# A change to a kernel

A Trainium2 kernel in Tile. Each change is traced through the code before it is run; then its result is given, and at the end why.

## The inputs

From the reference program:

~~~python
D_MODEL = 1024
BATCH = 1
SEQ = 256
DEPTH = 2
DEC_BATCH = 1
DEC_SEQ = 1024
PAST_LEN = 512
GRID_W = 64
MIX_W = D_MODEL
ATT_W = MIX_W // 2
SSM_W = MIX_W - ATT_W
N_HEADS = 4
D_V = ATT_W // N_HEADS
D_SUB = D_V // 2
ROPE_AXIS = D_SUB // 2
ROPE_THETA = 10000.0
Q_BLOCK = 128
SSM_CH = 16
SSM_GROUPS = SSM_W // SSM_CH
SSM_P = 64
D_FF = 2 * D_MODEL
CONV_W = 3
N_MOD = 6
EPS = 1e-6
kernel_name = 'hybrid_diffattn_s5_dit_step'
~~~

The reference program's inputs, by name, type and shape:

~~~text
x_prompt: float32 [1, 256, 1024]
x_sample: float32 [1, 1024, 1024]
cache_k: float32 [1, 2, 512, 4, 2, 64]
cache_v: float32 [1, 2, 512, 4, 128]
state_ssm: float32 [1, 2, 2, 32, 64, 2]
c: float32 [1, 1024]
c_ctx: float32 [1024]
w_mod: float32 [2, 1024, 6144]
b_mod: float32 [2, 6144]
g_norm1: float32 [2, 1024]
w_in: float32 [2, 1024, 2048]
q_norm: float32 [2, 64]
k_norm: float32 [2, 64]
lambda_q1: float32 [2, 64]
lambda_k1: float32 [2, 64]
lambda_q2: float32 [2, 64]
lambda_k2: float32 [2, 64]
subln_g: float32 [2, 128]
ssm_lambda_re: float32 [2, 2, 32, 64]
ssm_lambda_im: float32 [2, 2, 32, 64]
ssm_log_step: float32 [2, 2, 32]
ssm_b_re: float32 [2, 2, 32, 64, 16]
ssm_b_im: float32 [2, 2, 32, 64, 16]
ssm_c_re: float32 [2, 2, 32, 16, 64]
ssm_c_im: float32 [2, 2, 32, 16, 64]
ssm_d: float32 [2, 512]
w_glu: float32 [2, 512, 512]
b_glu: float32 [2, 512]
w_out: float32 [2, 1024, 1024]
g_norm2: float32 [2, 1024]
w_up: float32 [2, 1024, 4096]
conv_w: float32 [2, 3, 4096]
conv_b: float32 [2, 4096]
w_down: float32 [2, 2048, 1024]
~~~

## The kernel

This version passes the check below. Parts that the changes do not touch are left out, as marked.

~~~python
import contextlib
import itertools
import math
from contextlib import ExitStack
import concourse.bass as bass
import concourse.tile as tile
from concourse import mybir
from concourse._compat import with_exitstack
from concourse.masks import make_identity
F32 = mybir.dt.float32
F32R = mybir.dt.float32r
I32 = mybir.dt.int32
AF = mybir.ActivationFunctionType
ALU = mybir.AluOpType
AX = mybir.AxisListType
PSUM = bass.MemoryType.PSUM
DRAM = bass.MemoryType.DRAM
P = 128
D = 1024
KT = 8
NL = 1024
NC = 256
N = NL + NC
CH = ((0, 512, 0), (512, 512, 0), (1024, 256, 1))
GR = ((1, 2), (0,))
GC = ((512, N), (0, 512))
DEPTH = 2
H = 4
FF = 2048
EPS = 1e-6
# ... lines 31 to 37 stand in the diff
        dst = TAPS[name]
        nc.sync.dma_start(dst, ap.bitcast(F32) if ap.dtype == F32R else ap)
def dram(ap, off, pat):
    return bass.AP(tensor=ap.tensor, offset=ap.offset + off, ap=pat)
def f32(ap):
    return ap.bitcast(F32)
class with_bufs:
    def __init__(self, pool, **bufs):
        self.pool, self.bufs = pool, bufs
    def tile(self, shape, dt, tag, name, bufs=None):
        return self.pool.tile(shape, dt, tag=tag, bufs=bufs or self.bufs[tag], name=name)
class Carve:
    def __init__(self, get, size):
        self.get, self.size, self.cur, self.used, self.tags = get, size, None, 0, {}
    def tile(self, shape, dt, tag, bufs, name):
        n = math.prod(shape[1:])
        if tag not in self.tags:
            if self.cur is None or self.used + n > self.size:
                self.cur, self.used = self.get(), 0
            self.tags[tag] = self.cur[:, self.used:self.used + n]
            self.used += n
        ap = self.tags[tag] if dt == F32 else self.tags[tag].bitcast(dt)
        dims = "abcd"[:len(shape) - 1]
        if len(dims) == 1:
            return ap
        return ap.rearrange(f"p ({' '.join(dims)}) -> p {' '.join(dims)}", **dict(zip(dims, shape[1:])))
class Kern:
    def __init__(self, ctx, tc, a):
        self.tc, self.nc, self.a = tc, tc.nc, a
        self.ctx = ctx
        pool = lambda name, bufs, **kw: ctx.enter_context(tc.tile_pool(name=name, bufs=bufs, **kw))
        self.cst = pool("cst", 1)
        self.dp = pool("dp", 1, space=DRAM)
        self.psp, self.ptags, self.alias = None, {}, {}
        self.wp = pool("wp", 8)
        self.ap_ = pool("ap", 16)
        self.nm = 0
    def name(self, s):
        self.nm += 1
        return f"{s}_{self.nm}"
    def psum(self, alias=None, **tags):
        st = ExitStack()
        old = self.psp, self.ptags, self.alias
        self.psp = st.enter_context(self.tc.tile_pool(name=self.name("ps"), bufs=1, space=PSUM, reuse_waits="tile"))
        self.ptags, self.alias = tags, alias or {}
        def restore():
            self.psp, self.ptags, self.alias = old
        st.callback(restore)
        return st
    def bank(self, s="b"):
        tag = self.alias.get(s, s if s in self.ptags else "b")
        return self.psp.tile([P, 512], F32, tag=tag, bufs=self.ptags[tag], name=self.name(s))
    def A(self, s, dt=F32, pool=None, tag="A", cols=N):
        return (pool or self.ap_).tile([P, cols], dt, tag=tag, name=self.name(s))
    def raw(self, s="raw"):
        return self.wp.tile([P, 1024], F32, tag="raw", bufs=3, name=self.name(s))
    def split(self, src, eng_hi="act", eng_lo="pool", n=1024):
        nc = self.nc
        hi = self.wp.tile([P, 1024], F32R, tag="w", name=self.name("wh"))
        lo = self.wp.tile([P, 1024], F32R, tag="w", name=self.name("wl"))
        if eng_hi == "act":
            nc.scalar.copy(hi[:, :n], src[:, :n])
        else:
            nc.vector.tensor_copy(hi[:, :n], src[:, :n])
        if eng_lo == "pool":
            nc.gpsimd.tensor_tensor(lo[:, :n], src[:, :n], f32(hi)[:, :n], op=ALU.subtract)
        else:
            nc.vector.tensor_tensor(lo[:, :n], src[:, :n], f32(hi)[:, :n], op=ALU.subtract)
        return hi, lo
# ... lines 107 to 120 left out
    def sincos(self, pool, sn, cs, ang, n, tag):
# ... lines 122 to 128 left out
        v.tensor_scalar(k, k, MAGIC, None, op0=ALU.subtract)
# ... lines 130 to 137 left out
        v.scalar_tensor_tensor(sn, sn, 1.0, r, op0=ALU.add, op1=ALU.mult)
        v.tensor_scalar(cs, z, -1.0 / 3628800, None, op0=ALU.mult)
        for c in (1.0 / 40320, -1.0 / 720, 1.0 / 24, -0.5):
            v.scalar_tensor_tensor(cs, cs, c, z, op0=ALU.add, op1=ALU.mult)
        v.tensor_scalar(cs, cs, 1.0, None, op0=ALU.add)
        for _ in range(2):
# ... lines 144 to 162 stand in the diff
        make_identity(nc, self.ident)
        self.ones = cst.tile([P, 1], F32, name="ones")
        nc.vector.memset(self.ones, 1.0)
        self.zero = cst.tile([P, 1], F32, name="zero")
        nc.vector.memset(self.zero, 0.0)
        self.mhalf = cst.tile([P, 1], F32, name="mhalf")
        nc.vector.memset(self.mhalf, -0.5)
    def setup(self):
        nc, a, cst = self.nc, self.a, self.cst
        t = self.A("vab")
# ... lines 173 to 178 left out
        for nm, r0, n in (("g_norm1", 0, 8), ("g_norm2", 8, 8), ("b_mod", 16, 48), ("b_glu", 64, 4), ("conv_b", 68, 32)):
            nc.sync.dma_start(va[r0:r0 + n], row(a[nm]))
        nc.sync.dma_start(vb[0:96], a["conv_w"].rearrange("l w (r c) -> (w r) l c", c=P))
        nc.sync.dma_start(vb[96:97], row(a["subln_g"]))
        pb = self.bank()
        for l in range(DEPTH):
            nc.tensor.transpose(pb[:, l * P:(l + 1) * P], va[:, l], self.ident)
            nc.tensor.transpose(pb[:, (2 + l) * P:(3 + l) * P], vb[:, l], self.ident)
        V = cst.tile([P, 4, P], F32, name="V")
        nc.vector.tensor_copy(V, pb.rearrange("p (a b) -> p a b", a=4))
        self.VA, self.VB = [V[:, 0], V[:, 1]], [V[:, 2], V[:, 3]]
        tiles = lambda nm, n: [cst.tile([P, n, 2], F32, name=f"{nm}{l}") for l in range(DEPTH)]
        self.mod, self.A1, self.A2 = tiles("mod", 48), tiles("A1_", 8), tiles("A2_", 8)
# ... lines 192 to 196 left out
    def lambdas(self):
        nc, a, cst = self.nc, self.a, self.cst
# ... lines 199 to 207 left out
        self.nlam = cst.tile([P, 2], F32, name="nlam")
        self.subg = cst.tile([P, 2], F32, name="subg")
# ... lines 210 to 214 left out
    def mods(self, l, rounds):
        nc = self.nc
        for r in rounds:
            pb = self.bank("mod")
# ... lines 219 to 248 left out
        ss, sq = self.cst.tile([P, 10], F32, name="ss"), self.A("sq")
        xs, xp = a["x_sample"], a["x_prompt"]
# ... lines 251 to 272 left out
            t = self.wp.tile([P, 1024], F32, tag="raw", bufs=3, name=self.name("yn"))
# ... lines 274 to 287 left out
    def norm(self, pool, x, gr, A, B, hh, hl, tags=("T",), r=None):
        nc, v = self.nc, self.nc.vector
        c0, c1 = GC[gr]
# ... lines 291 to 304 left out
        rb = []
# ... lines 306 to 325 left out
    def column_sums(self, sq):
        ms, n = self.bank("ms"), sq.shape[1] // P
        for i in range(n):
            self.nc.tensor.matmul(ms[:, i:i + 1], sq[:, i * P:(i + 1) * P], self.ones, start=True, stop=True)
        return ms[:, 0:n]
# ... lines 331 to 334 left out
    def mm(self, wh, wl, wcol, kts, rh, rl, banks, gr=None, first=True, last=True):
        nc = self.nc
        for gr in (0, 1) if gr is None else (gr,):
            for n, (wk, k) in enumerate(kts):
                for p, (w, r) in enumerate(((wh, rh), (wh, rl), (wl, rh))):
                    for j in GR[gr]:
                        c0, cw, _ = CH[j]
                        nc.tensor.matmul(banks[j][:, 0:cw], w[:, wcol(wk):wcol(wk) + P], r[k][:, c0:c0 + cw],
                                         start=first and n == 0 and p == 0, stop=last and n == len(kts) - 1 and p == 2)
# ... lines 344 to 351 left out
        for _ in norm:
# ... lines 353 to 358 left out
    def wtile(self, w, col, kts=KT, row=0):
        t = self.raw()
        self.last_w = self.nc.sync.dma_start(t.rearrange("p (k c) -> p k c", k=kts),
                               w[row:row + kts * P, col:col + 1024 // kts].rearrange("(k p) c -> p k c", p=P))
        return t
# ... lines 364 to 456 left out
    def s5_setup(self, dst, tmp):
# ... lines 458 to 465 left out
        pb = self.bank("s5t")
        idm = self.ident[0:M, 0:M]
        st = ld[0:M, 256:512].rearrange("r (p e) -> r p e", e=2)
        for i, src in enumerate((ld[0:M, 0:128], ld[0:M, 128:256], st[:, :, 0], st[:, :, 1])):
# ... lines 470 to 473 left out
        for l, S in enumerate(dst):
# ... lines 475 to 530 left out
        for l, S in enumerate(dst):
# ... lines 532 to 553 left out
            Y, X = S["Y"], S["X"]
# ... lines 555 to 571 left out
        S, tiles = {}, []
# ... lines 573 to 583 left out
    def s5(self, pool, l, S, u_d, y_d, kt_d, new_ssm):
# ... lines 585 to 590 left out
        LE, LW, Bb, X, Y, mu, h0, h0s = (S[k] for k in ("LE", "LW", "Bb", "X", "Y", "mu", "h0", "h0s"))
# ... lines 592 to 684 left out
        def states(pr, E, WT, TP, U, tb, dec):
            Z, Q = t("Z", (2, 2, 160), 1), t("Q", (2, 2, 160), 1)
# ... lines 687 to 721 left out
            nc.scalar.copy(Hs[:, :, 1, 32], h0s[:, 1, gp])
            return Hs
        def outputs(pr, Hs, E, WT, TP, U, tb, dec):
            py = self.bank("y")
            for j in range(2):
                o = slice(j * 160, (j + 1) * 160)
# ... lines 728 to 731 left out
            nc.scalar.copy(ys, py[:, 0:320].rearrange("p (j c) -> p j c", j=2))
            for j in range(2):
                o = (2 * pr + j) * 16 * N
                nc.sync.dma_start(dram(y_d, o, [[128, 8], [N, 16], [1, 128]]), ys[:, j, 0:128])
                nc.sync.dma_start(dram(y_d, o + NL, [[32, 8], [N, 16], [1, 32]]), ys[:, j, 128:160])
        p = kernels(0, *prep(0))
        yield
        for pr in range(16):
            Hs = states(pr, *p)
            yield
            nxt = prep(pr + 1) if pr < 15 else None
            yield
            outputs(pr, Hs, *p)
            yield
            if nxt:
# ... lines 747 to 753 stand in the diff
            zm = self.A("z")
            nc.sync.dma_start(zm[:, 0:NL].rearrange("p (t c) -> p t c", t=8), dram(y_d, m * P * N + 896, [[N, P], [-128, 8], [1, 128]]))
            nc.sync.dma_start(zm[:, NL:N].rearrange("p (t c) -> p t c", t=8), dram(y_d, m * P * N + NL + 224, [[N, P], [-32, 8], [1, 32]]))
            nc.scalar.activation(zm, zm, AF.Gelu_apprx_tanh)
            h, lo = self.A("zh", F32R), self.A("zl", F32R)
            v.tensor_copy(h, zm)
            v.tensor_tensor(lo, zm, f32(h), op=ALU.subtract)
            z.append(zm)
            zh.append(h)
            zl.append(lo)
            yield
# ... lines 765 to 830 stand in the diff
                 "v": lambda h: a["cache_v"][0, l, :, h].rearrange("(i p) d -> p i d", p=P)}
        def load(src, n):
            t = pool.tile([P, 512], F32, tag="nat", bufs=3, name=self.name("nat"))
            nc.sync.dma_start(t[:, 0:n * P].rearrange("p (i c) -> p i c", c=P), src)
            return t
        def tr(t, n):
# ... lines 837 to 859 stand in the diff
            g.tensor_tensor(r2[0:64, o], x[64:128], f32(r2)[64:128, o], op=ALU.subtract)
        class Head:
# ... lines 862 to 868 stand in the diff
            s.VX = pool.tile([P, 512], F32, tag="vx", bufs=2, name=self.name("vx"))
            qt = lambda n: self.wp.tile([P, 1024], F32R, tag="w", name=self.name(n))
# ... lines 871 to 1012 stand in the diff
        nc, v = self.nc, self.nc.vector
        w = [self.VB[l][:, i * 32 + m:i * 32 + m + 1] for i in range(3)]
        for j, (c0, cw, s) in enumerate(CH):
            nc.scalar.activation(z[:, c0:c0 + cw], b[j][:, 0:cw], AF.Identity, bias=self.VA[l][:, 68 + m:69 + m], scale=w[1])
        def add(o0, n, bk, i0, wt):
            v.scalar_tensor_tensor(z[:, o0:o0 + n], b[bk][:, i0:i0 + n], wt, z[:, o0:o0 + n], op0=ALU.mult, op1=ALU.add)
# ... lines 1019 to 1030 left out
    def ffn(self, pool, l, x, hh, hl, norm, after):
        nc, v = self.nc, self.nc.vector
        def make(m):
            return self.split(self.wtile(self.a["w_up"][l], m * P)) + ({},)
        def use(m, st, gr):
            wh, wl, b = st
            b.update(self.banks("up", gr))
# ... lines 1038 to 1060 left out
        PR = dict(pool=pool, tag="PR")
        first = []
        ms = (16, 0, 17)
        self.staggered(3, lambda i: make(ms[i]), lambda i, st, gr: use(ms[i], st, gr) or (gr and first.append(st)), norm)
        prev = None
        for g in range(8):
# ... lines 1067 to 1076 left out
            if g < 7:
                prev = cur
        W = [[wdown(g, dq) for dq in range(2)] for g in (6, 7)]
        for gr in range(2):
# ... lines 1081 to 1093 left out
def tile_backbone(ctx: ExitStack, tc: tile.TileContext, a: dict, outs: list):
    nc = tc.nc
    y_prompt, y_sample, new_k, new_v, new_ssm = outs
    K = Kern(ctx, tc, a)
    SQ = [K.dp.tile([N, 512], F32, name=f"{s}_d{l}") for l in range(DEPTH) for s in "qkv"]
    region = lambda nm, **kw: tc.tile_pool(name=nm, bufs=1, reuse_waits="tile", **kw)
    x_d = [K.dp.tile([KT, P, N], F32, name=f"x_d{l}") for l in range(DEPTH)]
# ... lines 1101 to 1103 left out
    R = r3.enter_context(region("r3"))
    X = lambda: [R.tile([P, N], F32, tag="X", bufs=8, name=K.name("x")) for _ in range(KT)]
    x = X()
    RT = with_bufs(R, T=3, PR=4)
    ps = K.psum(b=8)
    K.constants()
    K.setup()
    ss = K.load_x(x)
    get = lambda pool: lambda n, nm: pool.tile([P, n], F32, tag=nm, bufs=1, name=K.name(nm))
    S0, _ = K.s5_views(get(R1P))
    S1, tiles1 = K.s5_views(lambda n, nm: K.A(nm))
    setup = K.s5_setup((S0, S1), Carve(lambda: K.A("s5w"), N))
    next(setup)
    for _ in K.mods(0, [0]):
        pass
    r = K.rms(ss, 10)
    next(setup, None)
    s5_d = K.dp.tile([P, sum(n for _, n in tiles1)], F32, name="s5_d")
# ... lines 1122 to 1125 left out
    K.lambdas()
    n1 = lambda gr, l, r=None: K.norm(RT, x, gr, K.A1[l], K.mod[l][:, 0:8, :], hh, hl, r=r)
    hh, hl = [], []
    for _ in n1(0, 0, r[:, 4:10]):
        pass
    for l in range(DEPTH):
# ... lines 1132 to 1138 stand in the diff
            for d in range(KT):
                nc.sync.dma_start(x_d[l][d], x[d])
        r3.close()
        if l:
            r1p = ExitStack()
            R1P = r1p.enter_context(region(f"r1p_{l}"))
            S0, tiles = K.s5_views(get(R1P))
            o = 0
            for t, n in tiles:
                nc.gpsimd.dma_start(t[:, 0:n], s5_d[:, o:o + n])
                o += n
        K.tabp = r1p.enter_context(region(f"r1q_{l}"))
        tables = K.rope_tables(K.tabp, l, "k", nc.gpsimd)
        ps.close()
        with region(f"r1_{l}") as R1, K.psum(b=3, si=2, y=1, kt=1, mod=1, alias=dict(ct="kt", wt="kt")):
            if True:
                weave(K.qkv(R1, l, hh, hl, tables, q_d, k_d, v_d, new_k, new_v), 30,
                      (K.s5(R1, l, S0, u_d, y_d, kt_d, new_ssm), 65, 26),
# ... lines 1157 to 1164 stand in the diff
        R = r3.enter_context(region(f"r3_{l}"))
        RT = with_bufs(R, T=3, PR=4)
        for _ in range(4):
            K.A("pr", pool=RT, tag="PR")
        X = lambda: [R.tile([P, N], F32, tag="X", bufs=8, name=K.name("x")) for _ in range(KT)]
# ... lines 1170 to 1187 stand in the diff
        hh, hl = [], []
        after = n1(0, l + 1) if l + 1 < DEPTH else K.store_x(x, y_prompt, y_sample, 0)
        K.ffn(RT, l, x, h2, l2, g1, after)
        for _ in after:
            pass
    for _ in K.store_x(x, y_prompt, y_sample, 1):
        pass
    ps.close()
    r3.close()
def weave(main, n, *others):
    done = [0] * len(others)
    for i in range(n):
        for j, (g, steps, over) in enumerate(others):
            while done[j] < min(steps, -(-(i + 1) * steps // over)):
                next(g, None)
                done[j] += 1
        next(main, None)
    for g in (main,) + tuple(o[0] for o in others):
        for _ in g:
            pass
def rope_constants():
    import numpy as np
    n = np.arange(NL)
    inv = (1.0 / (np.float32(10000.0) ** (np.arange(16, dtype=np.float32) / np.float32(16)))).astype(np.float32)
    out = np.zeros((NL, 2, 2, 2, 16), np.float32)
# ... lines 1213 to 1235 left out
~~~

## The check

Each version is built for the chip and then run in the instruction-level simulator with its race detector on. The run must end, and the outputs must be finite and agree with the reference within bounds. A version can fail by a data race, a semaphore race, a deadlock, NaN or inf, wrong values, a read of memory that it has not written, or a refusal by the build. The simulator fills memory that was never written with NaN and refuses most reads of bytes that still belong to an earlier tile. Tile gives a tile its slot at its first write; tiles of one tag take their slots in the order in which the code first writes them, while other ready work may be reordered; a deadlock over slots is found when the kernel is built.

## Change 1, to the kernel above

~~~diff
--- before.py
+++ after.py
@@ -31,7 +31,12 @@
 MAGIC = 12582912.0
 TAPS = None
 E0B = 5
-ATT_ORDER = (0, 1, 2, 3, 8, 9, 4, 5, 6, 7)
+FPOS = True
+LAG = 1
+BGS = ((0, 1, 4, 5, 8, 9, 12, 13), (0, 4, 8, 12), (0, 4, 8, 12), (0, 3, 4, 7, 8, 10, 11, 12, 14, 1), ())
+LATE, CUT = True, 4
+PLAN = ({2: "c", 3: "c", 4: "c", 5: "c", 6: "p", 7: "p", 10: "p", 11: "p", 14: "p", 15: "p"},) + 2 * ({2: "p", 3: "p", 5: "c", 6: "c", 7: "pf", 8: "c", 9: "fc", 10: "p", 11: "p", 13: "f", 14: "p", 15: "f"},) + ({5: "c", 6: "c", 7: "cf", 8: "c", 9: "f", 13: "f", 15: "f"}, {0: "f", 1: "f"})
+CTX_AT, FIN_AT, RA, AVN, AVK, PIPE = 2, 2, 3, (1,1,1), 0, False
 TCKW = dict(schedule_with_timeline_sim=True)
 def tap(nc, name, ap):
     if TAPS is not None and name in TAPS:
@@ -144,19 +149,32 @@
             v.tensor_tensor(z, sn, sn, op=ALU.mult)
             v.scalar_tensor_tensor(sn, sn, 2.0, cs, op0=ALU.mult, op1=ALU.mult)
             v.tensor_scalar(cs, z, -2.0, 1.0, op0=ALU.mult, op1=ALU.add)
-    def rsqrt(self, pool, v, n, tag, eng="pool"):
+    def rsqrt(self, pool, v, n, tag, eng="dve"):
+        y = pool.tile([P, 10], F32, tag=f"{tag}y", bufs=2, name=self.name(tag))[:, 0:n]
+        for _ in self.rsqrt_steps(pool, y, v, n, tag, eng):
+            pass
+        return y
+    def rsqrt_steps(self, pool, y, v, n, tag, eng="dve"):
         nc = self.nc
-        t = lambda s: pool.tile([P, 10], F32, tag=f"{tag}{s}", bufs=2, name=self.name(tag))[:, 0:n]
-        y, w = t("y"), t("w")
-        if eng == "pool":
-            nc.gpsimd.tensor_tensor(y, v, self.mhalf[:, 0:1].to_broadcast([P, n]), op=ALU.pow)
+        w = pool.tile([P, 10], F32, tag=f"{tag}w", bufs=2, name=self.name(tag))[:, 0:n]
+        steps = 1
+        if eng == "dve":
+            i = pool.tile([P, 10], I32, tag=f"{tag}i", bufs=2, name=self.name(tag))[:, 0:n]
+            nc.vector.tensor_scalar(i, v.bitcast(I32), 1, None, op0=ALU.logical_shift_right)
+            yield
+            nc.vector.tensor_scalar(y.bitcast(I32), i, -1.0, 1597463007.0, op0=ALU.mult, op1=ALU.add)
+            yield
+            steps = 3
         else:
             nc.scalar.activation(w, v, AF.Sqrt)
             nc.vector.reciprocal(y, w)
-        nc.vector.tensor_tensor(w, y, y, op=ALU.mult)
-        nc.vector.scalar_tensor_tensor(w, w, -0.5, v, op0=ALU.mult, op1=ALU.mult)
-        nc.vector.scalar_tensor_tensor(y, w, 1.5, y, op0=ALU.add, op1=ALU.mult)
-        return y
+        for _ in range(steps):
+            nc.vector.tensor_tensor(w, y, y, op=ALU.mult)
+            yield
+            nc.vector.scalar_tensor_tensor(w, w, -0.5, v, op0=ALU.mult, op1=ALU.mult)
+            yield
+            nc.vector.scalar_tensor_tensor(y, w, 1.5, y, op0=ALU.add, op1=ALU.mult)
+            yield
     def constants(self):
         nc, cst = self.nc, self.cst
         self.ident = cst.tile([P, P], F32, name="ident")
@@ -747,7 +765,7 @@
                 p = kernels(pr + 1, *nxt)
             yield
         nc.sync.dma_start(dram(new_ssm, l * 8192, [[2, 128], [256, 32], [1, 2]]), FS)
-    def glu(self, pool, l, y_d, o_d):
+    def glu(self, pool, l, y_d, o_d, out):
         nc, v = self.nc, self.nc.vector
         z, zh, zl = [], [], []
         for m in range(4):
@@ -765,66 +783,75 @@
         for m2 in range(2):
             wh, wl = self.split(self.wtile(self.a["w_glu"][l], m2 * 256, kts=4))
             for m in (2 * m2, 2 * m2 + 1):
-                big = self.psp.tile([P, 1024], F32, tag="S2", bufs=2, name=self.name("glu"))
-                b = [big[:, 0:512], big[:, 512:1024], self.bank("glu")]
+                b = [self.bank("glu") for _ in CH]
                 self.mm(wh, wl, lambda k: k * 256 + (m % 2) * P, [(k, k) for k in range(4)], zh, zl, b)
                 for j, (c0, cw, s) in enumerate(CH):
                     sg = pool.tile([P, 512], F32, tag="at", bufs=3, name=self.name("sg"))
                     nc.scalar.activation(sg[:, 0:cw], b[j][:, 0:cw], AF.Sigmoid, bias=self.VA[l][:, 64 + m:65 + m])
                     v.tensor_tensor(z[m][:, c0:c0 + cw], sg[:, 0:cw], z[m][:, c0:c0 + cw], op=ALU.mult)
-                nc.sync.dma_start(o_d[m], z[m])
-                yield
-    def exps(self, pool, banks, e0):
+                nc.sync.dma_start(o_d[:, m // 2, m % 2], z[m][:, 0:512])
+                yield
+        S = [self.A("o", F32R) for _ in range(5)]
+        for m in range(4):
+            h1, l1, h2, l2 = S[m][:, 0:512], S[m][:, 512:1024], S[m][:, 1024:1280], S[4][:, m * 256:(m + 1) * 256]
+            for h, lo, c in ((h1, l1, slice(512, 1024)), (h2, l2, slice(1024, N))):
+                nc.scalar.copy(h, z[m][:, c])
+                v.tensor_tensor(lo, z[m][:, c], f32(h), op=ALU.subtract)
+            out.append({1: (h1, l1), 2: (h2, l2)})
+            yield
+    def w_ssm(self, l, x_d, o_d, og, spare):
         nc, v = self.nc, self.nc.vector
-        s = lambda tag, n: pool.tile([P, n], F32, tag=tag, bufs=4, name=self.name(tag))
-        e1 = pool.tile([P, 1536], F32, tag="e1", bufs=2, name=self.name("e1"))
-        rs = s("rs", 2)
-        for i, (bs, e) in enumerate(zip(banks, (e0, e1))):
-            two = len(bs) > 1
-            bs = list(enumerate(bs))[::-1]
-            mx, ac = s("mx", 3), s("ac", 2) if two else rs[:, i:i + 1]
-            for j, (b, c0, w) in bs:
-                v.tensor_reduce(mx[:, j:j + 1], b, axis=AX.X, op=ALU.max, negate=True)
-            if two:
-                v.tensor_tensor(mx[:, 2:3], mx[:, 0:1], mx[:, 1:2], op=ALU.min)
-            for j, (b, c0, w) in bs:
-                nc.scalar.activation(e[:, c0:c0 + w], b, AF.Exp, bias=mx[:, 2:3] if two else mx[:, 0:1], accum_out=ac[:, j:j + 1])
-            if two:
-                v.tensor_tensor(rs[:, i:i + 1], ac[:, 0:1], ac[:, 1:2], op=ALU.add)
-        return e1, rs
-    def combine(self, pool, l, e0, e1, rs, nk, r0):
-        nc, v = self.nc, self.nc.vector
-        cf = pool.tile([P, 2], F32, tag="cf", bufs=4, name=self.name("cf"))
-        v.reciprocal(cf[:, 0:1], rs[:, 1:2])
-        v.scalar_tensor_tensor(cf[:, 1:2], rs[:, 0:1], self.nlam[:, l:l + 1], cf[:, 0:1], op0=ALU.mult, op1=ALU.mult)
-        for c0 in range(0, nk, 512):
-            c = slice(c0, min(c0 + 512, nk))
-            v.scalar_tensor_tensor(e0[:, c], e1[:, c], cf[:, 1:2], e0[:, c], op0=ALU.mult, op1=ALU.add)
-        nc.gpsimd.tensor_copy(r0, rs[:, 0:1])
-    def av(self, pool, es, vs, out):
-        nc = self.nc
-        po = self.bank("av")
-        nkt = len(vs)
-        def turn(kp):
-            pb = self.bank("aT")
-            for k2 in range(2):
-                for qi in range(2):
-                    k = 2 * kp + k2
-                    o = k2 * 256 + qi * P
-                    nc.tensor.transpose(pb[:, o:o + P], es[qi][:, k * P:(k + 1) * P], self.ident)
-            at = pool.tile([P, 512], F32, tag="at", bufs=3, name=self.name("at"))
-            nc.scalar.copy(at, pb)
-            return at
-        nxt = turn(0)
-        for kp in range(nkt // 2):
-            at, nxt = nxt, turn(kp + 1) if kp + 1 < nkt // 2 else None
-            for k2 in range(2):
-                k = 2 * kp + k2
-                nc.tensor.matmul(po[:, 0:256], vs[k], at[:, k2 * 256:(k2 + 1) * 256], start=k == 0, stop=k == nkt - 1)
-            if kp == nkt // 4 - 1:
-                yield
-        nc.scalar.copy(out, po[:, 0:256])
-    def attention(self, pool, l, q_d, k_d, v_d, oh, ol, glu):
+        ds = [(gr, d) for gr in range(2) for d in range(KT)]
+        def load_w(d):
+            nc.sync.dma_start(w.rearrange("p (k c) -> p k c", k=4),
+                              self.a["w_out"][l, 512:D, d * P:(d + 1) * P].rearrange("(k p) c -> p k c", p=P))
+        def load_x(gr, d):
+            nc.sync.dma_start(x[:, 0:GC[gr][1] - GC[gr][0]], x_d[d][:, GC[gr][0]:GC[gr][1]])
+        def split():
+            v.tensor_copy(hl[:, 0:512], w)
+            nc.gpsimd.tensor_tensor(hl[:, 512:1024], w, f32(hl)[:, 0:512], op=ALU.subtract)
+        hl, t1, t2 = (self.raw(n) for n in ("wo", "ws", "xs"))
+        hl = hl.bitcast(F32R)
+        w, x, spare[:] = t1[:, 0:512], t2[:, 0:768], (t1[:, 512:1024], t2[:, 768:1024])
+        load_w(0)
+        yield
+        split()
+        for n, (gr, d) in enumerate(ds):
+            if n + 1 < len(ds):
+                load_w(ds[n + 1][1])
+            load_x(gr, d)
+            if gr and not d:
+                og, ts = [], []
+                yield
+                for _ in range(2):
+                    ts.append(self.wp.tile([P, 1024], F32, tag="w", name=self.name("os")))
+                    nc.sync.dma_start(ts[-1].rearrange("p (m c) -> p m c", m=2), o_d[:, len(ts) - 1])
+                yield
+                for t in ts:
+                    yield
+                    for m in range(2):
+                        S, src = self.A("o", F32R), t[:, m * 512:(m + 1) * 512]
+                        nc.scalar.copy(S[:, 0:512], src)
+                        nc.gpsimd.tensor_tensor(S[:, 512:1024], src, f32(S)[:, 0:512], op=ALU.subtract)
+                        og.append({0: (S[:, 0:512], S[:, 512:1024])})
+                    yield
+            for j in GR[gr]:
+                yield
+                o, cw, s = CH[j]
+                b = self.bank("bg")
+                for k in range(4):
+                    h, lo = og[k][j]
+                    for p, (a, r) in enumerate(((0, h), (0, lo), (512, h))):
+                        nc.tensor.matmul(b[:, 0:cw], hl[:, a + k * P:a + (k + 1) * P], r, start=k == 0 and p == 0, stop=k == 3 and p == 2)
+                yield
+                xs = x[:, o - GC[gr][0]:o - GC[gr][0] + cw]
+                v.scalar_tensor_tensor(xs, b[:, 0:cw], self.mod[l][:, 16 + d, s:s + 1], xs, op0=ALU.mult, op1=ALU.add)
+                if j == GR[gr][-1]:
+                    self.last_x = nc.sync.dma_start(x_d[d][:, GC[gr][0]:GC[gr][1]], x[:, 0:GC[gr][1] - GC[gr][0]])
+                    if n + 1 < len(ds):
+                        split()
+        yield
+    def attention(self, pool, l, q_d, k_d, v_d, oh, ol, glu, bg, spare, rest):
         nc, a, v, g = self.nc, self.a, self.nc.vector, self.nc.gpsimd
         rows = lambda src, h, i0, n: src[i0 * P:(i0 + n) * P, h * P:(h + 1) * P].rearrange("(i p) c -> p i c", p=P)
         cache = {"k": lambda h: a["cache_k"][0, l, :, h].rearrange("(i p) s d -> p i (s d)", p=P),
@@ -837,23 +864,25 @@
             pb = self.bank("qkT")
             for i in range(n):
                 nc.tensor.transpose(pb[:, i * P:(i + 1) * P], t[:, i * P:(i + 1) * P], self.ident)
+            return pb, n
+        def sb(pb, n):
             x = pool.tile([P, 512], F32, tag="natT", bufs=2, name=self.name("natT"))
             nc.scalar.copy(x[:, 0:n * P], pb[:, 0:n * P])
             return x
-        def put_k(x, K, c0):
+        def put_k(x, K, c0, g=g, cp=g.tensor_copy):
             a0, a1 = K
             o = slice(c0, c0 + x.shape[1])
-            g.tensor_copy(a0[0:64, o], x[0:64])
-            g.tensor_copy(a1[64:128, o], x[64:128])
+            cp(a0[0:64, o], x[0:64])
+            cp(a1[64:128, o], x[64:128])
             g.tensor_tensor(a0[64:128, o], x[0:64], f32(a0)[0:64, o], op=ALU.subtract)
             g.tensor_tensor(a1[0:64, o], x[64:128], f32(a1)[64:128, o], op=ALU.subtract)
-        def put_q(x, Q, c0):
+        def put_q(x, Q, c0, g=g, cp=g.tensor_copy):
             o = slice(c0, c0 + x.shape[1])
             (q1, q2), (r1, r2) = Q
-            g.tensor_copy(q1[0:64, o], x[0:64])
-            g.tensor_copy(q2[64:128, o], x[0:64])
-            g.tensor_copy(r1[0:64, o], x[64:128])
-            g.tensor_copy(r2[64:128, o], x[64:128])
+            cp(q1[0:64, o], x[0:64])
+            cp(q2[64:128, o], x[0:64])
+            cp(r1[0:64, o], x[64:128])
+            cp(r2[64:128, o], x[64:128])
             g.tensor_tensor(q1[64:128, o], x[0:64], f32(q1)[0:64, o], op=ALU.subtract)
             g.tensor_tensor(q2[0:64, o], x[0:64], f32(q1)[0:64, o], op=ALU.subtract)
             g.tensor_tensor(r1[64:128, o], x[64:128], f32(r2)[64:128, o], op=ALU.subtract)
@@ -862,7 +891,9 @@
             pass
         def prep(h):
             s = Head()
+            put = lambda f, *a: f(*a, cp=v.tensor_copy) if h == 0 else f(*a)
             s.r0s = pool.tile([P, 10], F32, tag="r0s", bufs=2, name=self.name("r0s"))
+            s.ms = self.cst.tile([P, 10], F32, tag="oms", bufs=2, name=self.name("oms"))
             s.K = [self.A("k0", F32R), self.A("k1", F32R)]
             s.KX = [pool.tile([P, 512], F32R, tag="kx", bufs=4, name=self.name("kx")) for _ in range(2)]
             s.V = self.A("v")
@@ -871,142 +902,293 @@
             qc = lambda n: pool.tile([P, 256], F32R, tag="qc", bufs=4, name=self.name(n))
             s.Q = [(qt("q1"), qt("q2")), (qt("r1"), qt("r2"))]
             s.QC = [(qc("q1"), qc("q2")), (qc("r1"), qc("r2"))]
-            s.orw = None
+            s.orw = s.oh = None
             bk = lambda t, n: [t[:, k * P:(k + 1) * P] for k in range(n)]
-            s.lat = [[(s.K, 0, 512)], [(s.K, 512, 512)], [(s.K, 1024, 256), (s.KX, 0, 256)]], bk(s.V, 10) + bk(s.VX, 2), 1536
-            s.ctx = [[(s.KX, 256, 256)]], bk(s.VX, 4)[2:], 256
+            s.keys = [(s.K, 0, 512)], [(s.K, 512, 512)], [(s.K, 1024, 256), (s.KX, 0, 256)]
+            s.vl, s.vc = bk(s.V, 10) + bk(s.VX, 2), bk(s.VX, 4)[2:]
             tc_, tq = load(cache["k"](h), 4), load(rows(q_d, h, 0, 4), 4)
             yield s
-            put_k(tr(tc_, 4), s.K, 0)
-            yield
+            pb = tr(tc_, 4)
+            yield
+            put(put_k, sb(*pb), s.K, 0)
             tk = load(rows(k_d, h, 0, 4), 4)
-            put_q(tr(tq, 4), s.Q, 0)
+            yield
+            pb = tr(tq, 4)
+            yield
+            put(put_q, sb(*pb), s.Q, 0)
+            t2 = load(rows(k_d, h, 4, 4), 4)
             blk = lambda t, i, n: t[:, i * P:(i + n) * P].rearrange("p (i c) -> p i c", c=P)
             nc.sync.dma_start(blk(s.V, 0, 4), cache["v"](h))
             nc.sync.dma_start(blk(s.V, 4, 6), rows(v_d, h, 0, 6))
             nc.sync.dma_start(blk(s.VX, 0, 4), rows(v_d, h, 6, 4))
             yield
-            t2 = load(rows(k_d, h, 4, 4), 4)
-            put_k(tr(tk, 4), s.K, 512)
-            yield
+            pb = tr(tk, 4)
+            yield
+            put(put_k, sb(*pb), s.K, 512)
             t3 = load(rows(q_d, h, 4, 4), 4)
-            x = tr(t2, 4)
-            put_k(x[:, 0:256], s.K, 1024)
-            put_k(x[:, 256:512], s.KX, 0)
-            yield
+            yield
+            pb = tr(t2, 4)
+            yield
+            x = sb(*pb)
+            put(put_k, x[:, 0:256], s.K, 1024)
+            put(put_k, x[:, 256:512], s.KX, 0)
             t4 = load(rows(k_d, h, 8, 2), 2)
-            t5 = load(rows(q_d, h, 8, 2), 2)
-            put_k(tr(t4, 2)[:, 0:256], s.KX, 256)
-            yield
-            put_q(tr(t3, 4), s.Q, 512)
-            yield
-            put_q(tr(t5, 2)[:, 0:256], s.QC, 0)
-            yield
-        def scores(s, i):
-            keys = (s.lat if i < 8 else s.ctx)[0]
-            sl = slice((i % 8) * P, (i % 8) * P + P)
-            banks = []
-            for sub, q in enumerate(s.Q if i < 8 else s.QC):
-                S2 = self.psp.tile([P, 1024], F32, tag="S2", bufs=2, name=self.name("S2"))
-                S1 = self.bank("S1") if len(keys) > 2 else None
+            nc.sync.dma_start(t4[:, 256:512].rearrange("p (i c) -> p i c", c=P), rows(q_d, h, 8, 2))
+            yield
+            pb = tr(t3, 4)
+            yield
+            put(put_q, sb(*pb), s.Q, 512)
+            yield
+            pb = tr(t4, 4)
+            yield
+            x = sb(*pb)
+            put(put_k, x[:, 0:256], s.KX, 256)
+            put(put_q, x[:, 256:512], s.QC, 0)
+            yield
+        def scores(t, sub):
+            sl, q = slice(t.i * P, (t.i + 1) * P), t.s.Q[sub]
+            out = []
+            for j, pieces in enumerate(t.s.keys):
+                b = self.bank("S")
                 for p in range(2):
-                    for j, pieces in reversed(list(enumerate(keys))):
-                        b, o = (S2, j * 512) if j < 2 else (S1, 0)
-                        for n, (kk, c0, w) in enumerate(pieces):
-                            nc.tensor.matmul(b[:, o:o + w], q[p][:, sl], kk[sub][:, c0:c0 + w], start=p == 0 and n == 0,
-                                             stop=p == 1 and n == len(pieces) - 1)
-                            o += w
-                banks.append([(S2, 0, 1024), (S1, 1024, 512)] if S1 is not None else [(S2[:, 0:256], 0, 256)])
-            return banks
-        def finish(s):
-            orw, sq = s.orw, self.A("osq")
-            nc.scalar.activation(sq, orw, AF.Square)
-            ex = pool.tile([P, 10], F32, tag="ex", bufs=2, name=self.name("ex"))
-            v.scalar_tensor_tensor(ex, s.r0s, EPS, s.r0s, op0=ALU.mult, op1=ALU.mult)
-            ms = self.column_sums(sq)
-            m = pool.tile([P, 10], F32, tag="msv", bufs=2, name=self.name("msv"))
-            v.scalar_tensor_tensor(m, ms, 1.0 / P, ex, op0=ALU.mult, op1=ALU.add)
-            r = self.rsqrt(self.cst, m, 10, "ra")
-            yield
-            for j, (c0, cw, _) in enumerate(CH):
+                    o = 0
+                    for n, (kk, c0, w) in enumerate(pieces):
+                        nc.tensor.matmul(b[:, o:o + w], q[p][:, sl], kk[sub][:, c0:c0 + w], start=p == 0 and n == 0,
+                                         stop=p == 1 and n == len(pieces) - 1)
+                        o += w
+                out.append((b, j * 512, 512))
+            return out
+        small = lambda tag, n: pool.tile([P, n], F32, tag=tag, bufs=6, name=self.name(tag))
+        class Tile:
+            def __init__(t, h, i):
+                t.i, t.s = (i + 4) % 8 if h == H - 1 else i, heads[h]
+                t.e = [pool.tile([P, 1536], F32, tag=f"e{j}", bufs=b, name=self.name(f"e{j}")) for j, b in ((0, E0B), (1, 2))]
+                t.rs = t.s.r0s[:, t.i:t.i + 1], small("rs", 1)
+                t.ac = [None, None]
+        def maxima(bs):
+            mx = small("mx", 4)
+            for j, (b, c0, w) in enumerate(bs):
+                v.tensor_reduce(mx[:, j:j + 1], b, axis=AX.X, op=ALU.max, negate=True)
+                yield
+            if len(bs) == 1:
+                return mx[:, 0:1]
+            v.tensor_reduce(mx[:, 3:4], mx[:, 0:len(bs)], axis=AX.X, op=ALU.min)
+            return mx[:, 3:4]
+        def exps(t, sub, bs, mx):
+            many = len(bs) > 1
+            t.ac[sub] = small("ac", 3) if many else t.rs[sub]
+            for j, (b, c0, w) in enumerate(bs):
+                nc.scalar.activation(t.e[sub][:, c0:c0 + w], b, AF.Exp, bias=mx, accum_out=t.ac[sub][:, j:j + 1])
+                yield
+        def total(t, sub):
+            if t.ac[sub] is not t.rs[sub]:
+                v.tensor_reduce(t.rs[sub], t.ac[sub], axis=AX.X, op=ALU.add)
+        def combine(e0, e1, rs, t=None, out=None):
+            if t:
+                total(t, 1)
+                yield
+            cf = pool.tile([P, 2], F32, tag="cf", bufs=4, name=self.name("cf"))
+            v.reciprocal(cf[:, 0:1], rs[1])
+            yield
+            if PIPE:
+                yield
+            v.scalar_tensor_tensor(cf[:, 1:2], rs[0], self.nlam[:, l:l + 1], cf[:, 0:1], op0=ALU.mult, op1=ALU.mult)
+            yield
+            n = e0.shape[1]
+            for c0 in range(0, n, 512):
+                c = slice(c0, min(c0 + 512, n))
+                v.scalar_tensor_tensor((e0 if out is None else out)[:, c], e1[:, c], cf[:, 1:2], e0[:, c], op0=ALU.mult, op1=ALU.add)
+                yield
+        def av(s, es, vs, o):
+            nkt = len(vs)
+            def turn(kp):
+                pb = self.bank("aT")
+                for k2 in range(2):
+                    for qi in range(2):
+                        k = 2 * kp + k2
+                        c = k2 * 256 + qi * P
+                        nc.tensor.transpose(pb[:, c:c + P], es[qi][:, k * P:(k + 1) * P], self.ident)
+                at = pool.tile([P, 512], F32, tag="at", bufs=3, name=self.name("at"))
+                nc.scalar.copy(at, pb)
+                return at
+            nxt = turn(0)
+            yield
+            po = self.bank("av")
+            for kp in range(nkt // 2):
+                at, nxt = nxt, turn(kp + 1) if kp + 1 < nkt // 2 else None
+                for k2 in range(2):
+                    k = 2 * kp + k2
+                    nc.tensor.matmul(po[:, 0:256], vs[k], at[:, k2 * 256:(k2 + 1) * 256], start=k == 0, stop=k == nkt - 1)
+                if nxt is None:
+                    if s.orw is None:
+                        s.orw = self.A("orw")
+                    nc.scalar.copy(s.orw[:, o:o + 256], po[:, 0:256])
+                    sq = pool.tile([P, 256], F32, tag="osq", bufs=1, name=self.name("osq"))
+                    nc.scalar.activation(sq, po[:, 0:256], AF.Square)
+                yield nxt is None
+            ex = pool.tile([P, 2], F32, tag="ex", bufs=2, name=self.name("ex"))
+            r0 = s.r0s[:, o // P:o // P + 2]
+            v.scalar_tensor_tensor(ex, r0, EPS, r0, op0=ALU.mult, op1=ALU.mult)
+            for i in range(2):
+                nc.tensor.matmul(po[:, 256 + i:257 + i], sq[:, i * P:(i + 1) * P], self.ones, start=True, stop=True)
+            v.scalar_tensor_tensor(s.ms[:, o // P:o // P + 2], po[:, 256:258], 1.0 / P, ex, op0=ALU.mult, op1=ALU.add)
+        def context(s):
+            es, e = (spare[1], spare[0][:, 0:256]), spare[0]
+            for i in (8, 9):
+                sl = slice((i - 8) * P, (i - 7) * P)
+                b = self.bank("ctx")
+                for sub, q in enumerate(s.QC):
+                    for p in range(2):
+                        nc.tensor.matmul(b[:, sub * 256:(sub + 1) * 256], q[p][:, sl], s.KX[sub][:, 256:512], start=p == 0, stop=p == 1)
+                yield
+                mx, rs = small("mx", 4), (s.r0s[:, i:i + 1], small("rs", 1))
+                v.tensor_reduce(mx[:, 0:2], b.rearrange("p (s k) -> p s k", s=2), axis=AX.X, op=ALU.max, negate=True)
+                for sub in range(2):
+                    c = slice(sub * 256, (sub + 1) * 256)
+                    nc.scalar.activation(e[:, c], b[:, c], AF.Exp, bias=mx[:, sub:sub + 1], accum_out=rs[sub])
+                yield
+                yield
+                for _ in combine(e[:, 0:256], e[:, 256:512], rs, out=es[i - 8]):
+                    pass
+                if i == 8:
+                    yield
+            avs.append(av(s, es, s.vc, NL))
+            yield
+        def finish(s, chunks):
+            i0, i1 = min(CH[j][0] for j in chunks) // P, max(CH[j][0] + CH[j][1] for j in chunks) // P
+            r = self.cst.tile([P, 10], F32, tag="ray", bufs=2, name=self.name("ra"))
+            steps = self.rsqrt_steps(self.cst, r[:, i0:i1], s.ms[:, i0:i1], i1 - i0, "ra")
+            trickle.append(steps)
+            yield
+            yield
+            while trickle:
+                drip()
+            for j in chunks:
+                c0, cw, _ = CH[j]
                 b = self.bank("rb")
                 for i in range(c0 // P, (c0 + cw) // P):
                     nc.tensor.transpose(b[:, i * P - c0:(i + 1) * P - c0], r[:, i:i + 1].to_broadcast([P, P]), self.ident)
-                v.scalar_tensor_tensor(orw[:, c0:c0 + cw], orw[:, c0:c0 + cw], self.subg[:, l:l + 1], b[:, 0:cw],
-                                       op0=ALU.mult, op1=ALU.mult)
-                yield
-            h, lo = self.A("oah", F32R), self.A("oal", F32R)
-            nc.scalar.copy(h, orw)
-            g.tensor_tensor(lo, orw, f32(h), op=ALU.subtract)
-            oh.append(h)
-            ol.append(lo)
-            yield
-        order = ATT_ORDER
-        tiles = [(h, i) for h in range(H) for i in order]
-        heads = {}
+                yield
+                c = slice(c0, c0 + cw)
+                v.scalar_tensor_tensor(s.orw[:, c], s.orw[:, c], self.subg[:, l:l + 1], b[:, 0:cw], op0=ALU.mult, op1=ALU.mult)
+                if j != chunks[-1]:
+                    yield
+            if s.oh is None:
+                s.oh, s.ol = self.A("oah", F32R), self.A("oal", F32R)
+                oh.append(s.oh)
+                ol.append(s.ol)
+            c = slice(i0 * P, i1 * P)
+            nc.scalar.copy(s.oh[:, c], s.orw[:, c])
+            g.tensor_tensor(s.ol[:, c], s.orw[:, c], f32(s.oh)[:, c], op=ALU.subtract)
+            yield
+        heads, avs, late, trickle = {}, [], [], []
         def start(h):
             g = prep(h)
             heads[h] = next(g)
             return g
-        first = start(0)
+        def both(g):
+            for _ in g:
+                if next(g, 0) == 0:
+                    return
+                yield
+        first = both(start(0))
         for _ in itertools.zip_longest(glu, first):
             pass
-        nk = lambda s, i: (s.lat if i < 8 else s.ctx)[2]
-        def expo(n):
-            h, i = tiles[n]
-            e0 = pool.tile([P, 1536], F32, tag="e0", bufs=E0B, name=self.name("e0"))
-            return (e0,) + self.exps(pool, banks.pop(n), e0)
-        banks = {0: scores(heads[0], order[0])}
-        cur = None
-        es, nxt, fin, avs = [], None, None, None
-        for n in range(len(tiles) + 1):
-            if n < len(tiles):
-                h, i = tiles[n]
-                if i == order[1] and h + 1 < H:
-                    nxt = start(h + 1)
-                if n + 1 < len(tiles):
-                    h2, i2 = tiles[n + 1]
-                    banks[n + 1] = scores(heads[h2], i2)
-                new = expo(n)
-            if avs is not None:
-                next(avs, None)
-            if cur is not None:
-                hp, ip = tiles[n - 1]
-                s = heads[hp]
-                self.combine(pool, l, *cur, nk(s, ip), s.r0s[:, ip:ip + 1])
-                es.append(cur[0])
-                for gen in (nxt, fin):
-                    if gen is not None:
-                        next(gen, None)
-                if len(es) == 2:
-                    if avs is not None:
-                        for _ in avs:
-                            pass
-                    if s.orw is None:
-                        s.orw = self.A("orw")
-                    avs = self.av(pool, es, (s.lat if ip < 8 else s.ctx)[1], s.orw[:, (ip // 2) * 256:(ip // 2 + 1) * 256])
-                    es = []
-                if ip == order[1] and hp > 0:
-                    fin = finish(heads[hp - 1])
-            cur = new
-            yield
-        for _ in avs:
-            pass
-        for _ in finish(heads[H - 1]):
-            pass
+        def turn_av(n=1):
+            for _ in range(n):
+                if late and late[0][1] >= LAG:
+                    next(late.pop()[0], None)
+                if late:
+                    late[0][1] += 1
+                if avs and next(avs[0], 0) == 1:
+                    late.append([avs.pop(0), 0])
+        step = lambda g: next(g or iter(()), None)
+        def drip():
+            if trickle and next(trickle[0], 0) == 0:
+                trickle.pop()
+        order = self.tc.manual_schedule(engines={mybir.EngineType.PE, mybir.EngineType.DVE, mybir.EngineType.Activation})
+        with order:
+            tiles = [(h, i) for h in range(H) for i in range(8)]
+            nxt = fin = ctx = None
+            step(bg)
+            step(bg)
+            done, pair = None, []
+            t = None
+            for n, (h, i) in enumerate(tiles + [(H, 0)]):
+                prev, t = t, Tile(h, i) if h < H else None
+                if i == 1:
+                    nxt = start(h + 1) if h + 1 < H else None
+                if i == 0:
+                    ctx = context(heads[h]) if h < H else None
+                if i == 3 and 0 < h < H:
+                    fin = finish(heads[h - 1], (0, 1, 2))
+                if h == H:
+                    step(fin)
+                    fin = finish(heads[H - 1], (1, 2))
+                for sub in range(2):
+                    if t:
+                        bs = scores(t, sub)
+                    plan = PLAN[h].get(2 * i + sub, "")
+                    gens = [{"p": nxt, "c": ctx, "f": fin}[x] for x in plan]
+                    if 2 * i + sub in BGS[h]:
+                        gens.append(bg)
+                    after = [gen for gen in gens if (LATE if gen is bg else FPOS)]
+                    for gen in gens:
+                        if gen not in after:
+                            step(gen)
+                    turn_av(AVN[0])
+                    for gen in after:
+                        step(gen)
+                    if sub == 0:
+                        small_ops = combine(*prev.e, prev.rs, prev) if prev else iter(())
+                    if t:
+                        m = maxima(bs)
+                        while True:
+                            try:
+                                next(m)
+                            except StopIteration as x:
+                                mx = x.value
+                                break
+                            drip()
+                        for k, _ in enumerate(exps(t, sub, bs, mx)):
+                            if k == AVK:
+                                turn_av(AVN[1 + sub])
+                        if len(bs) <= AVK:
+                            turn_av(AVN[1 + sub])
+                    for _ in itertools.islice(small_ops, CUT) if sub == 0 else small_ops:
+                        drip()
+                    if sub == 0 and prev:
+                        pair.append(prev.e[0])
+                        if len(pair) == 2:
+                            avs.append(av(prev.s, pair, prev.s.vl, (prev.i // 2) * 256))
+                            pair = []
+                    elif sub and t:
+                        total(t, 0)
+                    for gen in gens:
+                        step(gen)
+            for gen in (fin, bg):
+                for _ in gen:
+                    pass
+            while avs or late:
+                turn_av()
+        rest.append(finish(heads[H - 1], (0,)))
+        yield
     def accumulate(self, l, x, banks, gt, d):
         for j, b in banks.items():
             c0, cw, s = CH[j]
             self.nc.vector.scalar_tensor_tensor(x[d][:, c0:c0 + cw], b[:, 0:cw], self.mod[l][:, gt + d, s:s + 1],
                                                 x[d][:, c0:c0 + cw], op0=ALU.mult, op1=ALU.add)
-    def w_out(self, l, x, oh, ol, norm):
+    def w_out(self, l, x, oh, ol, norm, rest):
         for gr in range(2):
             for d in range(KT):
-                wh, wl = self.split(self.wtile(self.a["w_out"][l], d * P))
+                if d % 2 == 0:
+                    with self.tc.issue_after(self.last_x.ins):
+                        w = self.wtile(self.a["w_out"][l], d * P, kts=4)
+                    wh, wl = self.split(w)
                 b = self.banks("wo", gr)
-                order = [(k, k) for k in (0, 1, 2, 4, 5, 6, 7, 3)]
-                self.mm(wh, wl, lambda k: k * P, order, oh, ol, b, gr)
+                self.mm(wh, wl, lambda k: k * 256 + d % 2 * P, [(k, k) for k in range(4)], oh, ol, b, gr)
                 self.accumulate(l, x, b, 16, d)
+                next(iter(()) if gr else rest, None)
                 if gr and d in (1, 3, 5):
                     next(norm)
     def conv(self, l, z, b, m):
@@ -1132,7 +1314,7 @@
         u_d = K.dp.tile([512, N], F32, name=f"u_d{l}")
         y_d = K.dp.tile([512, N], F32, name=f"y_d{l}")
         kt_d = K.dp.tile([32, 16, 240], F32, name=f"kt_d{l}")
-        o_d = K.dp.tile([4, P, N], F32, name=f"o_d{l}")
+        o_d = K.dp.tile([P, 2, 2, 512], F32, name=f"o_d{l}")
         q_d, k_d, v_d = SQ[3 * l:3 * l + 3]
         K.u_proj(RT, l, hh, hl, u_d, n1(1, l, None if l else r[:, 0:4]))
         with tc.issue_after(K.last_w.ins) if l == 0 else contextlib.nullcontext():
@@ -1157,8 +1339,9 @@
                       (itertools.chain(K.mods(0, [1, 2]), K.mods(1, [0, 1, 2])) if l == 0 else iter(()), 40, 30))
         r1p.close()
         oh, ol = [], []
-        with region(f"r2_{l}") as R2, K.psum(aT=3, av=1, alias=dict(qkT="aT", ms="aT", rb="aT", S1="aT", glu="aT")):
-            for _ in K.attention(R2, l, q_d, k_d, v_d, oh, ol, K.glu(R2, l, y_d, o_d)):
+        with region(f"r2_{l}") as R2, K.psum(S=5, aT=2, av=1, alias=dict(qkT="aT", ms="aT", rb="aT", glu="S", ctx="aT", bg="aT")):
+            og, spare, rest = [], [], []
+            for _ in K.attention(R2, l, q_d, k_d, v_d, oh, ol, K.glu(R2, l, y_d, o_d, og), K.w_ssm(l, x_d[l], o_d, og, spare), spare, rest):
                 pass
         ps = K.psum(b=8)
         r3 = ExitStack()
@@ -1170,18 +1353,10 @@
         x = X()
         for d in range(KT):
             nc.sync.dma_start(x[d], x_d[l][d])
-        for m in range(4):
-            h_, l_ = K.A("osh", F32R), K.A("osl", F32R)
-            o = K.A("os", pool=RT, tag="T")
-            nc.sync.dma_start(o, o_d[m])
-            nc.scalar.copy(h_, o)
-            nc.vector.tensor_tensor(l_, o, f32(h_), op=ALU.subtract)
-            oh.append(h_)
-            ol.append(l_)
         hh, hl = [], []
         n2 = lambda gr: K.norm(RT, x, gr, K.A2[l], K.mod[l][:, 24:32, :], hh, hl, ("PR", "PR", "PR", "PR", "T", "T"))
         g0 = n2(0)
-        K.w_out(l, x, oh, ol, g0)
+        K.w_out(l, x, oh, ol, g0, rest[0])
         for _ in g0:
             pass
         g1, h2, l2 = n2(1), hh, hl
~~~

### Trace

1. The hunks in order:
   - Constants: LAG, BGS, PLAN, CUT and AVN.
   - `rsqrt` becomes a DVE integer seed plus three Newton steps, as the generator `rsqrt_steps`.
   - `glu`: S banks, `o_d` reshaped to [P,2,2,512], and five packed "A" tiles.
   - New `w_ssm`: three raw tiles, "bg" banks, a read-modify-write of `x_d`.
   - `attention`: split `prep`, `scores` by half, `av` with a late tail, `context` in spare raw columns, `finish` by chunks, and a manual order for PE, DVE and Activation.
   - `w_out` contracts only rows 0 to 511.
   - Caller: PSUM S=5, aT=2, av=1. The `os` reload goes.

2. `rsqrt_steps`: does fp32 arithmetic spoil the integer seed? The shift is exact on raw bits. The multiply-add near 1.6e9 rounds to about 128 units, a tiny seed error, and three Newton steps follow. `w` and `i` are written before they are read. `steps` is 3 on this branch, so accuracy holds.

3. `w_ssm` mathematics. `w` holds rows 512 to 1023 as k*128 columns, and `hl` holds high at 0 and low at 512. The triples (0,h), (0,lo), (512,h) give the three products. Group 0 uses keys 1 and 2 from `glu`: `S[m]` holds 512+512+256 columns, and `S[4]` holds four 256-wide lows. Group 1 reloads `o_d[:, 0]` and `o_d[:, 1]`, written as `o_d[:, m // 2, m % 2]`, giving key 0. The gate is `mod[16 + d]`, and `w_out` adds rows 0 to 511 with the same gate, so the sum is complete. `x = X()` reloads `x_d` after the stores, and these DRAM tiles are tracked by Tile.

4. Do the generators finish? `prep` has 12 steps after its first yield. PLAN gives "p" six stages in heads 0, 1 and 2, two steps each: 12. `context` has 8 steps and "c" four stages: 8. `finish` on three chunks has 8 and "f" four stages: 8. The last head's `finish` on (1, 2) gets four steps and is drained by the closing loop, as is `bg` (56 yields). All end.

5. Is `s.ms` written before `finish` reads it? Per stage `turn_av` runs twice, and a 12-block `av` needs 7 steps plus the tail. In head 1 the pair (6,7) of head 0 is appended at the end of stage 0, takes its seventh step at stage 4, and its tail runs at stage 5. `finish` starts at stage 7, so the values exist. For the last head, tiles run 4..7 then 0..3, so (1, 2) is ready first. Chunk 0 waits in `rest`, which starts after `while avs or late` has emptied.

6. Does `av` transpose a tile before `combine` finishes it? CUT=4 takes the total, the reciprocal, the coefficient and columns 0 to 511. In the next stage, `turn(0)` and `turn(1)` touch only columns 0 to 511. The remaining columns are combined at that stage's end, and `turn(2)` comes one stage later.

7. Slots of tag "A" (16). Head 1 late: og 5, K/V of two heads 6, orw 2, oh and ol 2, total 15. Head 2 early: 5+3+3, the older V, orw, oh and ol, again 15. At head 2 stage 15 oh1 and ol1 arrive. Bg has had 18+8 steps, and step 33, the last group 0 matmul, falls in stage 12, so og's five are free by then. Head 3: K/V 3, og 4, oh and ol 6, orw 2, total 15. Inside `glu`, S comes after the last read of zh and zl. It fits.

8. Other slots. Tag "w" (8): two heads of Q make 8. The two `os` tiles come at head 3 stage 0, after head 2's last scores, with only four Q live. Raw (3): `hl`, `t1`, `t2`, taken after `glu` has split its weights. e0 (5): in head 0 at stage 12, tiles 2 to 6 are live, exactly five. e1 (2): current and previous only. `osq` (1) and the av bank (1): `turn_av` pops the late tail before the next `av`'s second step, the first to write `po`.

9. Bank tag aT (2). `prep`, `context`, `finish` and `bg` hold a bank from their first step of a stage to the end-of-stage step, and `turn` takes one in between. At head 1 stage 8, ctx and bg both hold one. There the first `turn_av` is pair (0,1)'s seventh step, and the second finds `avs` empty, so no third is needed.

10. Head 3 stage 7 is tighter. `c` is at step 5 (ctx bank), and bg, at step 43, holds a bank. The `turn_av` inside `exps` is pair (0,1)'s step 6, `turn(5)`, a third aT bank. Is this a cycle? PE stalls on the transposes, and Activation stalls on the copy `at`, with the ctx Exp queued behind it. DVE is not behind either: the maxima use score matmuls issued earlier, the rest of `combine` uses earlier exponentials, and the ctx maximum needs a matmul already issued. Then bg's `scalar_tensor_tensor` needs only its own matmul and a loaded `x`, and it releases the bg bank. `turn(5)` proceeds. This rests on the manual order holding per engine, as `engines={...}` reads, not as one line across engines.

11. S banks: three per half out of five. The third bank of the next half waits for an Exp issued earlier, so no cycle arises. `po[:, 256:258]` with `start=True` clears bits, not data, as the Trainium skill's PSUM page states. The accumulation in columns 0 to 255 had ended.

12. Spare columns: `es[1]` aliases `e[:, 0:256]`, written in place element by element. `es[0]` is `t2[:, 768:1024]`, beyond the 768 columns of `x`. The next head's `context` rewrites them only after the old transposes were issued, and Tile tracks the overlap.

13. Operands: GpSimd touches only SBUF (`put_k`, `split`, `ol`). DVE copies in `put_q` have one input. Late `finish` uses `cst` tiles and `orw`, none from the closed r2 region, and "rb" falls back to tag "b".

14. The counts close. The riskiest access is `turn(5)` in head 3 stage 7, closed by bg's DVE accumulate. The forecast is a pass, with deadlock as the chief residual.

Verdict before the run: it passes the check (chance of passing: 69 in 100).

### Result

The version passed the check.

## Why change 1 passed

A near version read memory that it had not written, or went out of bounds:

~~~text
RuntimeError: Attempt to read data for sbuf tensor r0s_1631_7413 (id: 1219) accessed memory that's potentially conflicting with
  - r0s_1161_5568 (line 900, id: 932)
~~~

From that version to this one (the hunks that bear on the fault; 10 others are left out):

~~~diff
--- before.py
+++ after.py
@@ -969,5 +964,5 @@
                 t.i, t.s = (i + 4) % 8 if h == H - 1 else i, heads[h]
                 t.e = [pool.tile([P, 1536], F32, tag=f"e{j}", bufs=b, name=self.name(f"e{j}")) for j, b in ((0, E0B), (1, 2))]
-                t.rs = t.s.r0s[:, i:i + 1], small("rs", 1)
+                t.rs = t.s.r0s[:, t.i:t.i + 1], small("rs", 1)
                 t.ac = [None, None]
         def maxima(bs):
~~~

The riskiest place is the last head, where `t.i = (i + 4) % 8` makes tile position differ from loop position. Three indices must follow `t.i`: the query slice in `scores`, the output offset `(prev.i // 2) * 256`, and the softmax-sum column. In the passing version `t.rs = t.s.r0s[:, t.i:t.i + 1]` writes columns 4 and 5 for the first pair, and the tail of `av` reads `s.r0s[:, o // P:o // P + 2]` with o = 512, the same two columns.

The near version wrote `t.s.r0s[:, i:i + 1]`, so the first two tiles filled columns 0 and 1 while the tail still read 4 and 5. Tag `r0s` has `bufs=2`, so the last head's tile likely takes the slot of the head two before, which is how `r0s_1631` meets `r0s_1161`. Columns not yet written still belong to that earlier tile. The message names both tiles but not the reading instruction, so the `ex` operation is the likely reader. The deciding rule, that the simulator refuses most reads of bytes still belonging to an earlier tile, is the check's own, and the message shows such a refusal. Heads 0 to 2 have `t.i == i`, so they were unaffected.

Slots also close: `turn(5)` in head 3 stage 7 gets its aT bank once bg's DVE accumulate runs.

On a chip. No chip run of this version is shown, and a pass in the simulator leaves that open.

The trace in hindsight. Steps 4 to 10 carried the forecast: the generator counts, the `av` timing and the bank stall in head 3 stage 7 recount as written, including bg at step 43. The pass settles step 10's doubt about a deadlock for this build.

Step 5 came nearest the near version's fault, noting that "tiles run 4..7 then 0..3", but it followed only `s.ms`. It never paired the writer's `r0s` column with the tail's read, so the riskiest index went unchecked. Step 10 rested on `manual_schedule` keeping order per engine, whose code is not printed. The trace named no second fault.

To carry over. When a change permutes the order in which tiles are processed, check that every per-tile column, written or read, uses the permuted index, especially in a tile whose slot an earlier head used.
